# A change to a kernel

A Trainium2 kernel in Tile for eight cores. Each change is traced through the code before it is run; then its result is given, and at the end why.

## The inputs

From the reference program:

~~~python
D_MODEL = 1024
BATCH = 1
SEQ = 512
DEPTH = 1
D_MIX = D_MODEL
D_ATTN = D_MIX // 2
D_SSM = D_MIX - D_ATTN
ATTN_HEADS = 4
ATTN_QK_DIM = D_ATTN // (2 * ATTN_HEADS)
ATTN_V_DIM = D_ATTN // ATTN_HEADS
SSM_GROUP_WIDTH = 16
SSM_GROUPS = D_SSM // SSM_GROUP_WIDTH
SSM_STATE = 64
D_IN_PROJ = 3 * D_ATTN + D_SSM
N_EXPERTS = 32
TOP_K = 4
D_FF = D_MODEL
SWIGLU_LIMIT = 7.0
SWIGLU_ALPHA = 1.702
Q_BLOCK = 128
MOE_BLOCK = 128
RMS_EPS = 1e-6
DT_MIN = 1e-3
DT_MAX = 1e-1
MASK_VALUE = -1e30
kernel_name = 'hybrid_diffattn_s5_moe_block'
~~~

The reference program's inputs, by name, type and shape, before any split over the cores:

~~~text
x: bfloat16 [1, 512, 1024]
c: bfloat16 [1, 1024]
w_ada: bfloat16 [1, 1024, 6144]
b_ada: bfloat16 [1, 6144]
norm1_g: bfloat16 [1, 1024]
w_in: bfloat16 [1, 1024, 2048]
lq1: bfloat16 [1, 64]
lk1: bfloat16 [1, 64]
lq2: bfloat16 [1, 64]
lk2: bfloat16 [1, 64]
subln_g: bfloat16 [1, 128]
ssm_a_re: bfloat16 [1, 32, 64]
ssm_a_im: bfloat16 [1, 32, 64]
ssm_log_dt: bfloat16 [1, 32]
ssm_b_re: bfloat16 [1, 32, 64, 16]
ssm_b_im: bfloat16 [1, 32, 64, 16]
ssm_c_re: bfloat16 [1, 32, 16, 64]
ssm_c_im: bfloat16 [1, 32, 16, 64]
ssm_d: bfloat16 [1, 512]
w_glu: bfloat16 [1, 512, 512]
b_glu: bfloat16 [1, 512]
w_out: bfloat16 [1, 1024, 1024]
norm2_g: bfloat16 [1, 1024]
w_router: bfloat16 [1, 1024, 32]
b_router: bfloat16 [1, 32]
w1: bfloat16 [1, 32, 1024, 2048]
b1: bfloat16 [1, 32, 2048]
w2: bfloat16 [1, 32, 1024, 1024]
b2: bfloat16 [1, 32, 1024]
final_g: bfloat16 [1024]
~~~

## The kernel

This version passes the check below. Parts that the changes do not touch are left out, as marked.

~~~python
import math
import concourse.bass as bass
from concourse import mybir
A8 = ("core_a", "core_b", "hbm")
BF = mybir.dt.bfloat16
F32 = mybir.dt.float32
I32 = mybir.dt.int32
ACT = mybir.ActivationFunctionType
OP = mybir.AluOpType
AX = mybir.AxisListType
GROUPS = [list(range(8))]
NEG = -1.0e30
EPS = 1e-6
LAMBDA_INIT = 0.8 - 0.6 * math.exp(0.0)
def input_shard_spec():
    return {
        "w_ada": (None, None, A8),
        "b_ada": (None, A8),
        "ssm_a_re": (None, A8, None),
        "ssm_a_im": (None, A8, None),
        "ssm_log_dt": (None, A8),
        "ssm_b_re": (None, A8, None, None),
# ... lines 23 to 31 left out
def kernel(tc, ins, outs):
# ... lines 33 to 36 left out
    def sync_dep(later, earlier):
        tc.add_manual_dep(
            later.ins, earlier.ins.name,
            mybir.DependencyInfo(mybir.DependencyClass.Sync, mybir.DependencyReason.DATA),
            reason="pace loads",
        )
    vt, vs = nc.vector.tensor_tensor, nc.vector.tensor_scalar
    stt = nc.vector.scalar_tensor_tensor
# ... lines 45 to 47 left out
    ):
        def psum_maker(pool, sizes):
            def make(dt=F32, tag="b"):
                if dt == F32:
                    return pool.tile([128, 512], F32, name="ps" + tag, tag=tag, bufs=sizes[tag])
                return pool.tile([128, 1024], BF, name="pb" + tag, tag=tag, bufs=sizes[tag])
            return make
        ident = kp.tile([128, 128], BF, name="ident")
        onesf = kp.tile([128, 128], F32, name="onesf")
        onesb = kp.tile([128, 128], BF, name="onesb")
        triu = kp.tile([128, 128], BF, name="triu")
        iotab = kp.tile([128, 128], BF, name="iotab")
        nhalf = kp.tile([128, 8], F32, name="nhalf")
        modT = kp.tile([128, 8, 6], F32, name="modT")
        vecs = kp.tile([128, 97], F32, name="vecs")
        x2h = kp.tile([128, 512], F32, name="x2h")
        g2h = kp.tile([128, 512], F32, name="g2h")
        fgh = kp.tile([128, 512], BF, name="fgh")
        b2x = kp.tile([68, 1024], BF, name="b2x")
        pre = kp.tile([128, 8, 512], BF, name="pre", tag="hall")
# ... lines 68 to 70 left out
        gR = kp.tile([128, 8, 4], F32, name="gR")
        def modvec(i):
            return modT[:].rearrange("p a b -> p (a b)")[:, i * 8:(i + 1) * 8]
        wt = {}
        def weight_in(e, pool):
            a = pool.tile([128, 8, 2048], BF, name="w1t", tag="w1t")
            wt[e, 0] = a
            src = ins["w1"][0, e].rearrange("(k p) f -> p k f", p=128)
            return [(a[:, 2 * c:2 * c + 2, :], src[:, 2 * c:2 * c + 2, :]) for c in range(4)]
        def weight_out(e, pool):
            b = pool.tile([128, 8, 1024], BF, name="w2t", tag="w2t")
            wt[e, 1] = b
            src = ins["w2"][0, e].rearrange("(k p) f -> p k f", p=128)
            return [(b[:, 4 * c:4 * c + 4, :], src[:, 4 * c:4 * c + 4, :]) for c in range(2)]
        def issue(chunks, after=None):
            for dst, src in chunks:
                d = nc.sync.dma_start(out=dst, in_=src)
                if after is not None:
                    sync_dep(d, after)
        ENG = mybir.EngineType
# ... lines 91 to 94 left out
        ):
            pst = psum_maker(ppa, {"a": 4, "b": 2, "c": 1, "y": 1})
            identf = ap.tile([128, 128], F32, name="identf")
            wrt = ap.tile([128, 8, 32], BF, name="wrt")
            brb = ap.tile([128, 32], BF, name="brb")
            brbc = ap.tile([128, 32], F32, name="brbc")
            qTr = ap.tile([128, 256], mybir.dt.float32r, name="qTr")
            kT = ap.tile([128, 512], mybir.dt.float32r, name="kT")
            uT = ap.tile([128, 512], BF, name="uT")
            vN = ap.tile([128, 4, 128], BF, name="vN")
            rx = ap.tile([128, 4], F32, name="rx")
            sp = ap.tile([128, 24, 2], F32, name="sp")
            dt_, are, rr, mag, phi, em, s1, c1, sh_, cm1, nr, ni, den, fr, fi, tA, tB, aim, tC, tD = [sp[:, i, :] for i in range(20)]
            cosT = ap.tile([128, 2, 512], BF, name="cosT")
            sinT = ap.tile([128, 2, 512], BF, name="sinT")
            bT = ap.tile([64, 512], BF, name="bT")
            cT = ap.tile([128, 3, 256], BF, name="cT")
            lamsl = ap.tile([128, 2], F32, name="lamsl")
            cbs = ap.tile([128, 768], BF, name="cbs")
            dsk = ap.tile([128, 1], F32, name="dsk")
            mrow = ap.tile([128, 2, 128], BF, name="mrow")
            g2s = ap.tile([128, 4], BF, name="g2s")
            azS = ap.tile([128, 8, 2, 128], BF, name="azS")
            PI = 3.1415925
            def rsq(out, in_, mean):
                vs(out=out, in0=in_, scalar1=mean, scalar2=EPS, op0=OP.mult, op1=OP.add)
                return nc.gpsimd.tensor_tensor(out=out, in0=out, in1=nhalf[:, 0:out.shape[-1]], op=OP.pow)
            with tc.sbuf_pool(name="p1", bufs=1) as p1:
                rowsC = p1.tile([8, 128], BF, name="rowsC")
                rowsA = p1.tile([6, 128], BF, name="rowsA")
                rowsB = p1.tile([14, 128], BF, name="rowsB", tag="rB")
                rows2 = p1.tile([70, 128], BF, name="rows2")
                ldt = p1.tile([2, 2], BF, name="ldt")
                wada = p1.tile([128, 8, 768], BF, name="wada", tag="wada")
                xs = p1.tile([128, 4, 1024], BF, name="xs", tag="xs")
                win = p1.tile([128, 8, 448], BF, name="win", tag="win")
                bn = p1.tile([128, 2, 2, 16], BF, name="bn")
                cn = p1.tile([128, 2, 64], BF, name="cn")
                lq = p1.tile([1, 4, 64], BF, name="lq")
                wsa = ins["w_ada"][0].rearrange("(k p) f -> p k f", p=128)
                wsrc = ins["w_in"][0].rearrange("(k p) f -> p k f", p=128)
                def load_x(c):
                    return nc.sync.dma_start(out=xs[:, 2 * c:2 * c + 2, :],
                                             in_=ins["x"][0, 256 * c:256 * c + 256].rearrange("(b p) f -> p b f", p=128))
# ... lines 139 to 144 left out
                dmy = p1.tile([128, 8], F32, name="dmy")
# ... lines 146 to 158 left out
                czt = p1.tile([128, 1024], BF, name="cz", tag="junk")
# ... lines 160 to 163 left out
                iotat = p1.tile([128, 512], F32, name="iotat")
                nc.gpsimd.iota(iotat[:], pattern=[[1, 512]], base=0, channel_multiplier=0,
                               allow_small_or_imprecise_dtypes=True)
                m2 = p1.tile([128, 2, 4], F32, name="m2")
# ... lines 168 to 179 left out
                cv = p1.tile([128, 8], F32, name="cv")
                chl = p1.tile([128, 8, 2], BF, name="chl")
                cth = p1.tile([128, 8], F32, name="cth")
# ... lines 183 to 187 left out
                mk = p1.tile([128, 4], F32, name="mk")
                pmk = p1.tile([128, 1], F32, name="pmk")
# ... lines 190 to 195 left out
                def gemv(g, ks):
                    for i in range(6):
                        for k in ks:
                            mi = nc.tensor.matmul(pm_[:, 6 * i + 2 * g:6 * i + 2 * g + 2], lhsT=wada[:, k, i * 128:(i + 1) * 128],
                                                  rhs=chl[:, k, :], start=(k == ks[0]), stop=(k == ks[-1]))
                    return mi
# ... lines 202 to 209 left out
                va = p1.tile([128, 6], F32, name="va")
# ... lines 211 to 218 left out
                phii = p1.tile([128, 2], I32, name="phii")
# ... lines 220 to 223 left out
                ca = p1.tile([128, 2], F32, name="ca")
                cai = p1.tile([128, 2], I32, name="cai")
# ... lines 226 to 235 left out
                vb = p1.tile([128, 14], F32, name="vb")
                ms_ = p1.tile([128, 6], F32, name="ms_")
# ... lines 238 to 245 left out
                slg = p1.tile([1, 128], BF, name="slg", tag="rB")
                late = []
                def load(out, in_):
                    late.append((out, in_))
                load(out=win[:, :, 128:256], in_=wsrc[:, :, bass.ds(hd * 128 + 512, 128)])
                load(out=win[:, :, 0:128], in_=wsrc[:, :, bass.ds(hd * 128, 128)])
                for i, n in enumerate(("ssm_b_re", "ssm_b_im")):
                    load(out=bn[:, i], in_=ins[n][0].rearrange("(j g) p c -> (g p) j c", g=2))
                for i, n in enumerate(("ssm_c_re", "ssm_c_im")):
                    for dup in range(2):
                        load(out=cn[dup * 64:dup * 64 + 64, i, :], in_=ins[n][0].rearrange("g c p -> (g c) p"))
# ... lines 257 to 260 left out
                load(out=rows2[5:69, :], in_=ins["b1"][0].rearrange("e (a p) -> (e a) p", p=128))
                for i, n in enumerate(("lq1", "lk1", "lq2", "lk2")):
                    load(out=lq[0:1, i, :], in_=ins[n][0:1, :])
                load(out=slg[:], in_=ins["subln_g"][0:1, :])
                load(out=n2bc, in_=ins["norm2_g"][0:1, :].to_broadcast([128, 1024]))
                load(out=wglu, in_=ins["w_glu"][0].rearrange("(k p) f -> p k f", p=128))
                wout = ep.tile([128, 8, 1024], BF, name="wout", tag="w2t")
# ... lines 268 to 280 left out
                def table(eng, j, off):
                    cy = p1.tile([128, 512], F32, name="cy", tag="cy", bufs=2)
                    cyi = p1.tile([128, 512], I32, name="cyi", tag="cyi", bufs=2)
                    eng.tensor_scalar(out=cy[:], in0=iotat[:], scalar1=phi[:, j:j + 1], scalar2=off, op0=OP.mult, op1=OP.add)
                    eng.tensor_copy(cyi[:], cy[:])
                    eng.tensor_tensor(out=cy[:], in0=cy[:], in1=cyi[:], op=OP.subtract)
                    cys[j, off] = cy
                def table_sin(j, off):
                    dst = cosT if off else sinT
                    nc.scalar.activation(dst[:, j, :], cys[j, off][:], ACT.Sin, scale=2 * PI)
                xT = p1.tile([128, 8, 512], BF, name="xT", tag="xT")
                a1 = p1.tile([128, 8], F32, name="a1")
                ssx = p1.tile([128, 4], F32, name="ssx")
                wmod = p1.tile([128, 8, 768], BF, name="wmod", tag="wada")
                whi, wlo, whu = wmod[:, :, 0:384], wmod[:, :, 384:640], wmod[:, :, 640:768]
                shl = p1.tile([128, 8, 2], BF, name="shl")
                pu = pst(tag="a")
                def square(b):
                    jk = p1.tile([128, 1024], BF, name="junk", tag="junk")
                    nc.scalar.activation(jk[:], xs[:, b, :], ACT.Square, accum_out=ssx[:, b:b + 1])
                def xpose(b):
                    pt = pst(BF)
                    for k in range(8):
                        nc.tensor.transpose(pt[:, k * 128:(k + 1) * 128], xs[:, b, k * 128:(k + 1) * 128], ident[:])
                    nc.vector.tensor_copy(xT[:, :, b * 128:(b + 1) * 128], pt[:].rearrange("p (k f) -> p k f", k=8))
                pwm = pst(tag="y")
                def warm(n, rhs=None):
                    for _ in range(n):
                        nc.tensor.matmul(pwm[:], lhsT=ident[:], rhs=onesb[:].unsqueeze(1).to_broadcast([128, 4, 128]) if rhs is None else rhs, start=True, stop=True)
                nc.vector.reciprocal(den, den)
                vs(out=tA, in0=em, scalar1=-1.0, scalar2=1.0, op0=OP.mult, op1=OP.add)
                nc.vector.reciprocal(tB, tA)
                stt(out=em, in0=em, scalar=2.0, in1=tB, op0=OP.mult, op1=OP.mult)
                stt(out=cm1, in0=sh_, scalar=-2.0, in1=sh_, op0=OP.mult, op1=OP.mult)
                vt(out=tA, in0=em, in1=c1, op=OP.mult)
                stt(out=ni, in0=em, scalar=1.0, in1=s1, op0=OP.add, op1=OP.mult)
                vt(out=nr, in0=tA, in1=cm1, op=OP.add)
                vt(out=tB, in0=ni, in1=aim, op=OP.mult)
# ... lines 319 to 321 left out
                vt(out=fr, in0=tA, in1=tB, op=OP.add)
                vt(out=fi, in0=tC, in1=tD, op=OP.subtract)
                vt(out=fr, in0=fr, in1=den, op=OP.mult)
                vt(out=fi, in0=fi, in1=den, op=OP.mult)
                bd = p1.tile([128, 4, 64], BF, name="bd")
                nc.vector.memset(bd[:], 0.0)
                warm(3)
                table(nc.gpsimd, 0, 0.0)
                table(nc.gpsimd, 0, 0.25)
                square(0)
                square(1)
# ... lines 333 to 341 left out
                warm(4)
                stt(out=a1[:], in0=modvec(1), scalar=1.0, in1=vb[:, 0:8], op0=OP.add, op1=OP.mult)
                for k in range(8):
                    vs(out=whu[:, k, :].rearrange("p (a f) -> p a f", a=2), in0=win[:, k, 384:448].unsqueeze(1).to_broadcast([128, 2, 64]),
                       scalar1=a1[:, k:k + 1], scalar2=None, op0=OP.mult)
                    if k == 3:
                        rsq(rx[:], ssx[:], 1.0 / 1024)
                table(nc.gpsimd, 1, 0.0)
                table(nc.gpsimd, 1, 0.25)
                for k in range(8):
                    nc.tensor.matmul(pu[:], lhsT=whu[:, k, :], rhs=xT[:, k, :], start=(k == 0), stop=(k == 7))
                nc.vector.tensor_copy(shl[:, :, 0], modvec(0))
                vt(out=shl[:, :, 1], in0=modvec(0), in1=shl[:, :, 0], op=OP.subtract)
                shl2 = ap.tile([128, 8, 2], BF, name="shl2")
                nc.vector.tensor_copy(shl2[:, :, 0], modvec(3))
                vt(out=shl2[:, :, 1], in0=modvec(3), in1=shl2[:, :, 0], op=OP.subtract)
                rdg = p1.tile([128, 4, 128], F32, name="rdg", tag="rdg")
                prb = pst()
# ... lines 360 to 362 left out
                rbc = p1.tile([128, 512], F32, name="rbc")
# ... lines 364 to 370 left out
                def scale_hi(k):
                    nc.scalar.activation(whi[:, k, 0:256], win[:, k, 0:256], ACT.Copy, scale=a1[:, k:k + 1])
                def scale_lo(k):
                    stt(out=wlo[:, k, :], in0=win[:, k, 0:256], scalar=a1[:, k:k + 1], in1=whi[:, k, 0:256],
                        op0=OP.mult, op1=OP.subtract)
                for k in range(6):
                    scale_hi(k)
# ... lines 378 to 381 left out
                xq = p1.tile([128, 8, 256], BF, name="xq", tag="xq")
                nc.vector.tensor_copy(xq[:, :, 0:128], xT[:, :, bass.ds(hf * 128, 128)])
                nc.vector.tensor_copy(xq[:, :, 128:256], xT[:, :, bass.ds(384 - hf * 128, 128)])
                bt = p1.tile([128, 2, 2, 16], F32, name="bt")
# ... lines 386 to 388 left out
                for j in range(2):
                    for g in range(2):
                        rs = slice(g * 64, g * 64 + 64)
                        cs = slice((2 * j + g) * 16, (2 * j + g) * 16 + 16)
                        stt(out=bd[rs, j, cs], in0=bn[rs, 0, j, :], scalar=fr[rs, j:j + 1], in1=bt[rs, j, 0, :],
                            op0=OP.mult, op1=OP.subtract)
                        stt(out=bd[rs, 2 + j, cs], in0=bn[rs, 1, j, :], scalar=fr[rs, j:j + 1], in1=bt[rs, j, 1, :],
                            op0=OP.mult, op1=OP.add)
                qub = p1.tile([128, 2], F32, name="qub")
                uf = p1.tile([128, 512], F32, name="uf", tag="uf")
                nc.vector.tensor_reduce(out=qub[:, 1:2], in_=pb[:, 2:4], axis=AX.X, op=OP.add)
                vt(out=uf[:], in0=pu[:], in1=rbc[:], op=OP.mult)
                vs(out=uT[:], in0=uf[:], scalar1=qub[:, 1:2], scalar2=None, op0=OP.add)
                vt(out=mrow[0:48, 1, :], in0=prow[0:48, 0:128], in1=mrow[0:48, 0, :], op=OP.subtract)
                pq, pk = pst(tag="a"), pst(tag="a")
                bu = [p1.tile([128, 2, 512], BF, name=f"bu{j}", tag="bu", bufs=2) for j in range(2)]
                pbu = {}
                def bu_mm(j, i, tag):
                    pbu[j, i] = pst(tag=tag)
                    nc.tensor.matmul(pbu[j, i][:], lhsT=bT[:, i * 256 + j * 128:i * 256 + (j + 1) * 128],
                                     rhs=uT[0:64, :], start=True, stop=True)
                def bu_copy(j, i):
                    nc.scalar.copy(bu[j][:, i, :], pbu[j, i][:])
                def kq(w, k, first, last):
                    nc.tensor.matmul(pk[:], lhsT=w[:, k, 128:256], rhs=xT[:, k, :], start=first, stop=last)
                    nc.tensor.matmul(pq[:, 0:256], lhsT=w[:, k, 0:128], rhs=xq[:, k, :], start=first, stop=last)
# ... lines 415 to 441 left out
                mma = p1.tile([128, 8, 512], BF, name="mma", tag="xs")
                mm = [mma[:, 0:4, :], mma[:, 4:8, :]]
                ww = [p1.tile([128, 2, 512], BF, name=f"ww{j}", tag="cyi", bufs=2) for j in range(2)]
                zz = [p1.tile([128, 2, 512], BF, name=f"zz{j}", tag=("junk", "rdg")[j]) for j in range(2)]
                def rotate(j, eng):
                    for o, (i, tab) in enumerate(((0, cosT), (1, sinT), (1, cosT), (0, sinT))):
                        eng.tensor_tensor(out=mm[j][:, o, :], in0=bu[j][:, i, :], in1=tab[:, j, :], op=OP.mult)
                        if o % 2:
                            eng.tensor_tensor(out=ww[j][:, o // 2, :], in0=mm[j][:, o - 1, :], in1=mm[j][:, o, :],
                                              op=OP.add if o == 1 else OP.subtract)
                def scan(j, i):
                    nc.vector.tensor_tensor_scan(out=zz[j][:, i, :], data0=mag[:, j:j + 1].to_broadcast([128, 512]),
                                                 data1=ww[j][:, i, :], initial=0.0, op0=OP.mult, op1=OP.add)
                PR = ((cosT, 0, 0), (sinT, 0, 2), (sinT, 1, 1), (cosT, 1, 2))
                def emit(j, i, eng):
                    tab, z, cm = PR[i]
                    pr = p1.tile([128, 512], BF, name="pr", tag="pr", bufs=4)
                    eng.tensor_tensor(out=pr[:], in0=zz[j][:, z, :], in1=tab[:, j, :], op=OP.mult)
                    return pr, cm
                def accum(j, i, prc):
                    nc.tensor.matmul(py[:], lhsT=cT[:, prc[1], j * 128:(j + 1) * 128], rhs=prc[0][:],
                                     start=(j == 0 and i == 0), stop=(j == 1 and i == 3))
                rotate(1, nc.gpsimd)
                rotate(0, nc.vector)
                scan(0, 0)
                for k in range(8):
                    nc.scalar.activation(whi[:, k, 256:384], win[:, k, 256:384], ACT.Copy, scale=a1[:, k:k + 1])
                vbc = p1.tile([128, 128], F32, name="vbc")
                nc.scalar.copy(vbc[:], pb[:, 128:256])
                cbd = p1.tile([128, 4, 128], BF, name="cbd")
                for i in range(2):
                    for j in range(2):
                        for g in range(2):
                            nc.scalar.activation(cbd[:, 2 * i + j, g * 64:g * 64 + 64], cn[:, i, :], ACT.Copy,
                                                 scale=mk[:, 2 * j + g:2 * j + g + 1])
                lp = p1.tile([1, 2, 64], F32, name="lp", tag="lps")
                ls = p1.tile([1, 4], F32, name="ls")
                vt(out=lp[:], in0=lq[0:1, 0:4:2, :], in1=lq[0:1, 1:4:2, :], op=OP.mult)
                nc.vector.tensor_reduce(out=ls[:, 0:2], in_=lp[:], axis=AX.X, op=OP.add)
                nc.scalar.activation(ls[:, 2:4], ls[:, 0:2], ACT.Exp)
                nc.vector.tensor_reduce(out=qub[:, 0:1], in_=pb[:, 0:2], axis=AX.X, op=OP.add)
                qT = p1.tile([128, 512], F32, name="qT", tag="uf")
                vt(out=qT[:, 0:128], in0=pq[:, 0:128], in1=rbc[:, bass.ds(hf * 128, 128)], op=OP.mult)
# ... lines 485 to 492 left out
                mbc = p1.tile([128, 3, 1024], F32, name="mbc", tag="wada")
                g1bc, s2bc, a2bc = mbc[:, 0, :], mbc[:, 1, :], mbc[:, 2, :]
                def rowcast_mm(i, half, tag="b"):
                    pr_ = pst(tag=tag)
                    for q in range(4):
                        r = i * 8 + half * 4 + q
                        sel = (ident[:, r:r + 1] if i < 5 else g2s[:, q:q + 1]).to_broadcast([128, 128])
                        for hl in range(2):
                            nc.tensor.matmul(pr_[:, q * 128:(q + 1) * 128], lhsT=sel, rhs=mrow[:, hl, :],
                                             start=(hl == 0), stop=(hl == 1))
                    return pr_
                def rowcast_out(i, half, dst, pr_):
                    sl = slice(half * 512, half * 512 + 512)
                    if i == 4:
                        nc.scalar.activation(dst[:, sl], pr_[:], ACT.Copy, bias=1.0)
                    else:
                        nc.scalar.copy(dst[:, sl], pr_[:])
                units = [(1, 4, 0), (1, 4, 1), (0, 2, 0), (0, 2, 1)]
                dn = {s: ap.tile([128, 8], F32, name=f"dn{s}") for s in range(2)}
                pes, pscs = {}, {}
                pea = p1.tile([128, 4, 512], BF, name="pea", tag="xq")
                def score(s, nk, m):
                    rs = slice(m * 64, m * 64 + 64)
                    psc = pst(tag="a")
                    nc.tensor.matmul(psc[:, 0:nk * 128], lhsT=qTr[rs, s * 128:(s + 1) * 128], rhs=kT[rs, 0:nk * 128],
                                     start=True, stop=False)
                    nc.tensor.matmul(psc[:, (nk - 2) * 128:nk * 128], lhsT=ident[:], rhs=cbs[:, s * 512:s * 512 + 256],
                                     start=False, stop=True)
                    pscs[s, m] = psc
                def warm_to(tile, n):
                    for _ in range(n):
                        nc.tensor.matmul(tile[:], lhsT=ident[:], rhs=onesb[:].unsqueeze(1).to_broadcast([128, 4, 128]),
                                         start=True, stop=True)
                def rowmax(s, nk, m):
                    d = dn[s]
                    nc.vector.tensor_reduce(out=d[:, m:m + 1], in_=pscs[s, m][:, 0:nk * 128], axis=AX.X, op=OP.max)
                    vs(out=d[:, 2 + m:3 + m], in0=d[:, m:m + 1], scalar1=-0.125, scalar2=None, op0=OP.mult)
                def expo(s, nk, m):
                    d = dn[s]
                    pe_ = pea[:, 2 * s + m, :]
                    nc.scalar.activation(pe_[:, 0:nk * 128], pscs[s, m][:, 0:nk * 128], ACT.Exp, scale=0.125,
                                         bias=d[:, 2 + m:3 + m], accum_out=d[:, 4 + m:5 + m])
                    pes[s, m] = pe_
                poss = {}
                def weigh(s, nk, m):
                    if m == 0:
                        poss[s] = pst(tag="a")
                    ptp = pst(BF)
                    pe_ = pes[s, m]
                    for kb in range(nk):
                        nc.tensor.transpose(ptp[:, kb * 128:(kb + 1) * 128], pe_[:, kb * 128:(kb + 1) * 128], ident[:])
                    pT = p1.tile([128, 512], BF, name="pT", tag="pT", bufs=2)
                    nc.scalar.copy(pT[:, 0:nk * 128], ptp[:, 0:nk * 128])
                    return pT
                def weigh_mm(s, nk, m, pT):
                    for kb in range(nk):
                        nc.tensor.matmul(poss[s][:, m * 128:(m + 1) * 128], lhsT=pT[:, kb * 128:(kb + 1) * 128],
                                         rhs=vN[:, kb, :], start=(kb == 0), stop=(kb == nk - 1))
# ... lines 551 to 564 left out
                for u in units[2:]:
                    rowmax(*u)
                    expo(*u)
                vt(out=ls[:, 0:1], in0=ls[:, 2:3], in1=ls[:, 3:4], op=OP.subtract)
                vs(out=ls[:, 0:1], in0=ls[:, 0:1], scalar1=LAMBDA_INIT, scalar2=None, op0=OP.add)
                slf = p1.tile([1, 128], F32, name="slf", tag="lps")
                vs(out=slf[:], in0=slg[:], scalar1=1.0 - LAMBDA_INIT, scalar2=None, op0=OP.mult)
                for b in range(4):
                    stt(out=vN[:, b, :], in0=pv[:, b * 128:(b + 1) * 128], scalar=rx[:, b:b + 1], in1=vbc[:],
                        op0=OP.mult, op1=OP.add)
                pT0 = weigh(*units[0])
# ... lines 576 to 592 left out
                scan(1, 1)
                j0 = [emit(0, i, nc.gpsimd) for i in range(4)]
                accum(0, 0, j0[0])
                accum(0, 1, j0[1])
# ... lines 597 to 601 left out
                accum(0, 3, j0[3])
                j1 = [emit(1, i, nc.gpsimd) for i in range(1)] + [emit(1, i, nc.vector) for i in range(1, 4)]
                weigh_mm(*units[2], pT2)
                weigh_mm(*units[3], pT3)
# ... lines 606 to 610 left out
                def combine(s):
                    d = dn[s]
                    po = poss[s]
                    o1 = ap.tile([128, 128], F32, name="o1", tag="o1", bufs=2)
                    nc.scalar.activation(o1[:], po[:, 128:256], ACT.Copy, scale=d[:, 7:8])
                    poss_of[id(o1)], dscale[id(o1)] = po[:, 0:128], d[:, 6:7]
                    oss = ap.tile([128, 4], F32, name="oss", tag="oss", bufs=2)
                    ojk = ap.tile([128, 128], BF, name="ojk", tag="ojk", bufs=2)
                    return o1, oss, ojk
                def combine_sq(o1, oss, ojk):
                    stt(out=o1[:], in0=poss_of[id(o1)], scalar=dscale[id(o1)], in1=o1[:], op0=OP.mult, op1=OP.subtract)
                    nc.scalar.activation(ojk[:], o1[:], ACT.Square, accum_out=oss[:, 0:1])
                def place_a(s, o1, oss, ojk):
                    on = ap.tile([128, 128], BF, name="on", tag="on", bufs=2)
                    vs(out=on[:], in0=o1[:], scalar1=oss[:, 2:3], scalar2=None, op0=OP.mult)
                    pto = pst(BF, tag="b")
                    nc.tensor.transpose(pto[:, 0:128], on[:], ident[:])
                    return pto
                def place_b(s, pto):
                    oT = ap.tile([128, 128], BF, name="oT", tag="oT", bufs=2)
                    vs(out=oT[:], in0=pto[:, 0:128], scalar1=lamsl[:, 1:2], scalar2=None, op0=OP.mult)
                    dst = azS[:, bass.ds(hf * 2, 2), 0, :] if s == 0 else azS[:, bass.ds(6 - hf * 2, 2), 0, :]
                    nc.vector.tensor_copy(dst, oT[:].unsqueeze(1).to_broadcast([128, 2, 128]))
# ... lines 634 to 638 left out
                yf = p1.tile([128, 512], F32, name="yf", tag="uf")
                yq = p1.tile([128, 512], F32, name="yq", tag="cy", bufs=2)
                HS = [slice(0, 256), slice(256, 512)]
                rsq(c1_[1][:, 2:3], c1_[1][:, 0:1], 1.0 / 128)
                for sl in HS:
                    stt(out=yf[:, sl], in0=uT[:, sl], scalar=dsk[:, 0:1], in1=py[:, sl], op0=OP.mult, op1=OP.add)
                    nc.scalar.activation(yq[:, sl], yf[:, sl], ACT.Square)
                rsq(c0_[1][:, 2:3], c0_[1][:, 0:1], 1.0 / 128)
                def yq_poly(sl):
                    vs(out=yq[:, sl], in0=yq[:, sl], scalar1=0.044715, scalar2=1.0, op0=OP.mult, op1=OP.add)
                    vt(out=yq[:, sl], in0=yq[:, sl], in1=yf[:, sl], op=OP.mult)
                    nc.scalar.activation(yq[:, sl], yq[:, sl], ACT.Tanh, scale=math.sqrt(2.0 / math.pi))
                def zout(i):
                    sl = HS[i]
                    for h in range(2):
                        stt(out=zS4[:, 2 * i:2 * i + 2, h, :], in0=yq[:, sl].rearrange("p (b f) -> p b f", b=2), scalar=1.0,
                            in1=yf[:, sl].rearrange("p (b f) -> p b f", b=2), op0=OP.add, op1=OP.mult)
                yq_poly(HS[0])
# ... lines 657 to 686 left out
                for h in range(2):
                    nc.gpsimd.tensor_tensor(out=a2bc[:, h * 512:h * 512 + 512], in0=a2bc[:, h * 512:h * 512 + 512],
                                            in1=n2bc[:, h * 512:h * 512 + 512], op=OP.mult)
                azw = p1.tile([128, 8, 448], BF, name="azR", tag="win")
                azR = azw[:].rearrange("p a b -> p (a b)")[:, 0:2048].rearrange("p (r t f) -> p r t f", r=8, t=2)
                with tc.collective(replica_groups=GROUPS, shared_outs=[azR], sems=1) as cc:
# ... lines 693 to 695 left out
                    cc.wait_inc(cc.sems[0], inc, acquire=[azR])
                azi = nc.gpsimd.memset(dmy[:, 0:1], 0.0)
                issue(e0[4:6] + e1a[0:2], azi)
                acb = p1.tile([128, 8, 512], BF, name="acb", tag="xs")
# ... lines 700 to 703 left out
                bgh = ap.tile([128, 4], F32, name="bgh")
# ... lines 705 to 710 left out
                for t in range(4):
                    pg = pst(tag="c" if t % 2 else "y")
                    for k in range(4):
                        nc.tensor.matmul(pg[:, 0:128], lhsT=wglu[:, k, t * 128:(t + 1) * 128], rhs=zc[:, k, :],
                                         start=(k == 0), stop=(k == 3))
                    nc.scalar.activation(tg[:, t, :], pg[:, 0:128], ACT.Tanh, scale=0.25, bias=bgh[:, t:t + 1])
                    stt(out=so[:, t, :], in0=tg[:, t, :], scalar=1.0, in1=zh[:, t, :], op0=OP.add, op1=OP.mult)
                for n in range(2):
                    for k in range(4):
# ... lines 720 to 725 left out
                x2t = p1.tile([128, 2048], F32, name="x2t", tag="xT")
                x2, hTf = x2t[:, 0:1024], x2t[:, 1024:2048]
                s2 = ap.tile([128, 4], F32, name="s2")
                hbr = hb
                pth = [pst(BF), pst(BF)]
                hT = p1.tile([128, 2, 512], BF, name="hT", tag="junk")
                plg = pst(tag="c")
                pwm = pst(tag="y")
                lg = ap.tile([128, 32], F32, name="lg")
                SLS = [slice(0, 512), slice(512, 1024)]
                for n in range(2):
                    vt(out=x2[:, SLS[n]], in0=pmx[n][:], in1=g1bc[:, SLS[n]], op=OP.mult)
                    vt(out=x2[:, SLS[n]], in0=x2[:, SLS[n]], in1=xb[:, SLS[n]], op=OP.add)
                    if n == 0:
                        nc.scalar.activation(hTf[:, SLS[0]], x2[:, SLS[0]], ACT.Square, accum_out=s2[:, 0:1])
                    (nc.gpsimd, nc.vector)[n].tensor_tensor(out=a2bc[:, SLS[n]], in0=x2[:, SLS[n]], in1=a2bc[:, SLS[n]], op=OP.mult)
                    nc.scalar.copy(hbr[:, SLS[n]], a2bc[:, SLS[n]])
                    warm_to(pwm, 2 if n else 8)
                    for k in range(4):
                        nc.tensor.transpose(pth[n][:, k * 128:(k + 1) * 128], hbr[:, n * 512 + k * 128:n * 512 + (k + 1) * 128], ident[:])
                stt(out=hTf[:, SLS[1]], in0=x2[:, SLS[1]], scalar=1.0, in1=x2[:, SLS[1]], op0=OP.mult, op1=OP.mult,
                    accum_out=s2[:, 1:2])
                vt(out=s2[:, 2:3], in0=s2[:, 0:1], in1=s2[:, 1:2], op=OP.add)
# ... lines 749 to 754 left out
                warm_to(pwm, 13)
                stt(out=lg[:], in0=plg[:, 0:32], scalar=s2[:, 3:4], in1=brbc[:], op0=OP.mult, op1=OP.add)
                m8 = ap.tile([128, 8], F32, name="m8")
                nm = ap.tile([128, 4], F32, name="nm")
                nc.vector.max(out=m8[:], in_=lg[:])
                vs(out=nm[:, 0:1], in0=m8[:, 0:1], scalar1=-1.0, scalar2=None, op0=OP.mult)
                eg = ap.tile([128, 32], F32, name="eg")
                gt = ap.tile([128, 32], F32, name="gt")
                nc.scalar.activation(eg[:], lg[:], ACT.Exp, bias=nm[:, 0:1])
                stt(out=hs, in0=a2bc[:, bass.ds(hf * 512, 512)], scalar=s2[:, 3:4], in1=s2bc[:, bass.ds(hf * 512, 512)],
                    op0=OP.mult, op1=OP.add)
                stt(out=gt[:], in0=lg[:], scalar=m8[:, 3:4], in1=eg[:], op0=OP.is_ge, op1=OP.mult, accum_out=nm[:, 1:2])
                nc.vector.reciprocal(nm[:, 2:3], nm[:, 1:2])
                vs(out=gt[:], in0=gt[:], scalar1=nm[:, 2:3], scalar2=None, op0=OP.mult)
                hall = kp.tile([128, 8, 512], BF, name="hall", tag="hall")
                with tc.collective(replica_groups=GROUPS, shared_outs=[gR[:], hall[:]], sems=2) as cc:
# ... lines 771 to 774 left out
                    cc.wait_inc(cc.sems[1], inc1, acquire=[gR[:]])
                hi_ = nc.gpsimd.memset(dmy[:, 0:1], 0.0)
                issue(e1a[2:3], hi_)
                vs(out=b2x[64:68, :], in0=b2x[64:68, :], scalar1=2.0, scalar2=None, op0=OP.mult)
# ... lines 779 to 782 left out
        ):
            pst = psum_maker(ppm, {"a": 4, "b": 3, "c": 1})
            G = mp.tile([128, 4, 4], F32, name="G")
            Gh = mp.tile([128, 16], F32, name="Gh")
            Mb = mp.tile([128, 5, 4], BF, name="Mb")
# ... lines 788 to 802 left out
            posm = mp.tile([128, 4, 4], F32, name="posm")
            pmf = posm[:].rearrange("p a b -> p (a b)")
            stt(out=pmf, in0=ppos[:, 0:16], scalar=1.0, in1=Mb[:, 0:4, :].rearrange("p a b -> p (a b)"), op0=OP.add, op1=OP.mult)
            vs(out=pmf, in0=pmf, scalar1=-1.0, scalar2=None, op0=OP.add)
            cf = mp.tile([128, 4], F32, name="cf")
            nb = mp.tile([128, 4], F32, name="nb")
            nbi = mp.tile([128, 4], I32, name="nbi")
            cum = mp.tile([128, 4], F32, name="cum")
            ovf = mp.tile([128, 24], F32, name="ovf")
            ovs = mp.tile([128, 24], F32, name="ovs")
            ovt = mp.tile([128, 24], F32, name="ovt")
            ovi = mp.tile([1, 32], I32, name="ovi")
            iof = mp.tile([128, 24], F32, name="iof")
            nc.gpsimd.iota(iof[:], pattern=[[1, 24]], base=0, channel_multiplier=0, allow_small_or_imprecise_dtypes=True)
            vs(out=cf[:], in0=pcn[:, 0:4], scalar1=-128.0, scalar2=0.0, op0=OP.add, op1=OP.max)
            vs(out=cf[:], in0=cf[:], scalar1=31.5, scalar2=1.0 / 64, op0=OP.add, op1=OP.mult)
# ... lines 819 to 826 left out
            for t in range(4):
                vs(out=ovt[:], in0=iof[:], scalar1=cum[:, t:t + 1], scalar2=None, op0=OP.is_ge)
                vt(out=ovf[:], in0=ovf[:], in1=ovt[:], op=OP.add)
                stt(out=ovs[:], in0=ovt[:], scalar=nb[:, t:t + 1], in1=ovs[:], op0=OP.mult, op1=OP.add)
            nc.vector.memset(ovi[:], 0)
            vs(out=ovi[0:1, 0:24], in0=ovf[0:1, :], scalar1=3.0, scalar2=None, op0=OP.min)
            nc.vector.tensor_copy(ovi[0:1, 25:26], cum[0:1, 3:4])
            b1u = mp.tile([128, 4, 16], F32, name="b1u")
            b1g = mp.tile([128, 4, 16], F32, name="b1g")
            nc.gpsimd.tensor_copy(b1g[:].rearrange("p a b -> p (a b)"), vecs[:, 33:97])
            nc.gpsimd.tensor_scalar(out=b1u[:].rearrange("p a b -> p (a b)"), in0=vecs[:, 33:97], scalar1=1.0, scalar2=None, op0=OP.add)
            PT = [mp.tile([128, 512], BF, name=f"PT{e}") for e in range(4)]
            CW = ((0, 320), (320, 192))
            rsX = [mp.tile([128, 8, w], BF, name=f"rsX{c}") for c, (_, w) in enumerate(CW)]
            def combine(c, b, terms, done):
                o, w = CW[c]
                for n in ((0,), (1,)) if c == 0 else ((0, 1),):
                    pc = pst(tag="a")
                    for i, (pt_, y_, K) in enumerate(terms):
                        nc.tensor.matmul(pc[:, 0:w * len(n)], lhsT=pt_[0:K, b * 128:(b + 1) * 128],
                                         rhs=y_[0:K, :].rearrange("p (n f) -> p n f", n=2)[:, n[0]:n[-1] + 1, o:o + w],
                                         start=(i == 0), stop=(i == len(terms) - 1))
                    done(c, slice(2 * b + n[0], 2 * b + n[-1] + 1), pc[:, 0:w * len(n)])
            for c in range(2):
                nc.gpsimd.memset(rsX[c][:], 0.0)
            ys = [mp.tile([128, 1024], BF, name=f"ys{e}") for e in range(4)]
            idf = mp.tile([128, 64], F32, name="idf")
            nc.vector.tensor_copy(idf[:], ident[:, 0:64])
            def dispatch(pcol, gcol, PTe, N, M=None, rows=False):
                oh = mp.tile([128, 4, 128], BF, name="oh", tag="oh", bufs=2)
                og = mp.tile([128, 4, 128], BF, name="og", tag="og", bufs=2)
                xg = mp.tile([128, 8, 128], BF, name="xg", tag="xg", bufs=2)
                for b in range(4):
                    vs(out=oh[:, b, 0:N], in0=iotab[:, 0:N], scalar1=pcol(b), scalar2=None, op0=OP.is_equal)
                for half in range(2):
                    px = pst()
                    if rows:
# ... lines 864 to 866 left out
                        xr = mp.tile([128, 512], BF, name="xr", tag="tt", bufs=2)
# ... lines 868 to 881 left out
                M = M or N
# ... lines 883 to 889 left out
            def hidden(xg, w1e, bg, bu_, N, rows=False):
                hte = mp.tile([128, 8, 128], BF, name="hte", tag="hte", bufs=2)
                for half in range(2):
                    pga, pup = pst(tag="a"), pst(tag="a")
                    if rows:
                        for z, pz in enumerate((pga, pup)):
# ... lines 896 to 900 left out
                            sr = mp.tile([128, 512], F32, name="sr", tag="ga", bufs=2)
# ... lines 902 to 912 left out
                    ga = mp.tile([128, 512], F32, name="ga", tag="ga", bufs=2)
                    up = mp.tile([128, 512], BF, name="up", tag="up", bufs=2)
                    tt = mp.tile([128, 512], BF, name="tt", tag="tt", bufs=2)
                    for q in range(4):
# ... lines 917 to 919 left out
                        vs(out=up[:, sl], in0=pup[:, sl], scalar1=bu_(f), scalar2=8.0, op0=OP.add, op1=OP.min)
                    nc.scalar.activation(tt[:, 0:4 * N], ga[:, 0:4 * N], ACT.Tanh, scale=0.851)
                    stt(out=ga[:, 0:4 * N], in0=tt[:, 0:4 * N], scalar=1.0, in1=ga[:, 0:4 * N], op0=OP.add, op1=OP.mult)
                    stt(out=hte[:, half * 4:half * 4 + 4, 0:N], in0=up[:, 0:4 * N].rearrange("p (a b) -> p a b", a=4), scalar=-6.0,
                        in1=ga[:, 0:4 * N].rearrange("p (a b) -> p a b", a=4), op0=OP.max, op1=OP.mult)
                return hte
            def output(hte, w2e, yse, N):
                for n in range(2):
                    py_ = pst()
                    for f in range(8):
                        nc.tensor.matmul(py_[0:N, :], lhsT=hte[:, f, 0:N], rhs=w2e[:, f, n * 512:(n + 1) * 512],
                                         start=(f == 0), stop=(f == 7))
                    if n == 0:
                        nc.vector.tensor_copy(yse[0:N, n * 512:(n + 1) * 512], py_[0:N, :])
                    else:
                        nc.scalar.copy(yse[0:N, n * 512:(n + 1) * 512], py_[0:N, :])
            GhV = Gh[:].rearrange("p (b e) -> p b e", e=4)
            SPE, DVE = mybir.EngineType.SP, mybir.EngineType.DVE
            def over_in(i, er, PTo, M=None):
                pm1 = mp.tile([128, 4], F32, name="pm1", tag="pm1")
                gm1 = mp.tile([128, 4], F32, name="gm1", tag="gm1")
                bgo = mp.tile([128, 16], F32, name="bgo", tag="bgo")
                buo = mp.tile([128, 16], F32, name="buo", tag="buo")
                sto = mp.tile([128, 1], F32, name="sto", tag="sto")
                nc.vector.tensor_copy(sto[:], ovs[:, 0:1] if i is None else ovs[:, bass.ds(i, 1)])
                nc.vector.tensor_copy(pm1[:].unsqueeze(2), posm[:, :, bass.ds(er, 1)])
                vs(out=pm1[:], in0=pm1[:], scalar1=sto[:, 0:1], scalar2=None, op0=OP.subtract)
                nc.vector.tensor_copy(gm1[:].unsqueeze(2), GhV[:, :, bass.ds(er, 1)])
                nc.vector.tensor_copy(bgo[:].unsqueeze(1), b1g[:, bass.ds(er, 1), :])
# ... lines 949 to 951 left out
            def load_over(ereg, w1o, w2o):
                for h in range(2):
                    for g in range(2):
                        cs = slice(g * 1024 + h * 512, g * 1024 + h * 512 + 512)
                        nc.sync.dma_start(out=w1o[:, :, cs],
                                          in_=ins["w1"][0, bass.ds(ereg, 1)].rearrange("o (k p) f -> p (o k) f", p=128)[:, :, cs])
                for h in range(2):
                    nc.sync.dma_start(
                        out=w2o[:, :, h * 512:(h + 1) * 512],
                        in_=ins["w2"][0, bass.ds(ereg, 1)].rearrange("o (k p) f -> p (o k) f", p=128)[:, :, h * 512:(h + 1) * 512])
            with tc.sbuf_pool(name="ep3", bufs=1, reuse_waits="tile") as ep3:
                xg0 = dispatch(lambda b: posm[:, b, 0:1], lambda b: GhV[:, b, 0:1], PT[0], 128)
                w1x = ep3.tile([128, 8, 2048], BF, name="w1t", tag="w1t")
                w2x = ep3.tile([128, 8, 1024], BF, name="w2t", tag="w2t")
                n_over = nc.values_load(ovi[0:1, 25:26], min_val=0, max_val=24)
                with tc.For_i(1, n_over, 1) as it:
                    er = nc.values_load(ovi[0:1, bass.ds(it, 1)], min_val=0, max_val=3)
                    PTx = mp.tile([128, 512], BF, name="PTx", tag="PT4")
                    yx = mp.tile([128, 1024], BF, name="yx", tag="ys4")
# ... lines 971 to 974 left out
                    def add_over(c, sl, pc):
                        rx_ = rsX[c][:, sl, :].rearrange("p a b -> p (a b)")
                        vt(out=rx_, in0=pc, in1=rx_, op=OP.add)
                    for c in range(2):
                        for b in range(4):
                            combine(c, b, [(PTx, yx, 64)], add_over)
                ys.append(mp.tile([128, 1024], BF, name="ys4", tag="ys4"))
                li = nc.gpsimd.memset(ys[4][96:97, 0:2], 0.0)
                issue(e1a[3:4] + weight_out(1, ep), li)
                issue(weight_in(2, ep3) + weight_out(2, ep3), li)
                e_first = nc.values_load(ovi[0:1, 0:1], min_val=0, max_val=3, engines=[SPE, DVE])
                PT.append(mp.tile([128, 512], BF, name="PT4", tag="PT4"))
                nc.gpsimd.tensor_copy(ys[4][64:68, :], b2x[64:68, :])
                units = []
                units.append((xg0, lambda f: b1g[:, 0, f:f + 1], lambda f: b1u[:, 0, 8 + f:9 + f]))
                for e in range(5):
                    N = 128 if e < 4 else 64
                    if e == 3:
                        issue(weight_in(3, ep) + weight_out(3, ep))
                    if e == 4:
                        wt[4, 0] = ep.tile([128, 8, 2048], BF, name="w1t", tag="w1t")
                        wt[4, 1] = ep.tile([128, 8, 1024], BF, name="w2t", tag="w2t")
                        load_over(e_first, wt[4, 0], wt[4, 1])
                    xg_, bg_, bu__ = units[e]
                    hte_ = hidden(xg_, wt[e, 0], bg_, bu__, N)
                    if e > 0:
                        output(*prev)
                    if e < 3:
                        x = dispatch(lambda b: posm[:, b, e + 1:e + 2], lambda b: GhV[:, b, e + 1:e + 2], PT[e + 1], 128)
                        units.append((x, (lambda f, e=e: b1g[:, e + 1, f:f + 1]), (lambda f, e=e: b1u[:, e + 1, 8 + f:9 + f])))
                    elif e == 3:
                        x, bgo, buo = over_in(None, e_first, PT[4], 68)
                        units.append((x, (lambda f: bgo[:, f:f + 1]), (lambda f: buo[:, 8 + f:9 + f])))
                    prev = (hte_, wt[e, 1], ys[e], N)
                output(*prev)
            with tc.sbuf_pool(name="tl", bufs=1, reuse_waits="tile") as tp:
                rsS = [tp.tile([128, 8, w], BF, name=f"rsS{c}") for c, (_, w) in enumerate(CW)]
                rsR = [tp.tile([128, 8, w], BF, name=f"rsR{c}") for c, (_, w) in enumerate(CW)]
                def add_all(c, sl, pc):
                    vt(out=rsS[c][:, sl, :].rearrange("p a b -> p (a b)"), in0=pc,
                       in1=rsX[c][:, sl, :].rearrange("p a b -> p (a b)"), op=OP.add)
                for c in range(2):
                    for b in range(4):
                        combine(c, b, [(PT[e], ys[e], 128 if e < 4 else 68) for e in range(5)], add_all)
                x3 = tp.tile([128, 512], F32, name="x3")
                ssq = tp.tile([128, 4], F32, name="ssq")
                jk2 = tp.tile([128, 512], BF, name="jk2")
                fs = [tp.tile([128, w + 2 * c], BF, name=f"fs{c}") for c, (_, w) in enumerate(CW)]
                fR = [tp.tile([128, 8, w + 2 * c], BF, name=f"fR{c}") for c, (_, w) in enumerate(CW)]
                with tc.collective(replica_groups=GROUPS, shared_outs=[rsR[0][:], rsR[1][:]], sems=2) as cc:
                    inc = [cc.remote_dma_broadcast_einops(rsR[c][:], rsS[c][:], remote_sem=cc.sems[c],
                                                          rearrange="R p S f -> S p R f") for c in range(2)]
                    for c in range(2):
                        cc.wait_inc(cc.sems[c], inc[c], acquire=[rsR[c][:]])
                for c, (o, w) in enumerate(CW):
                    sl = slice(o, o + w)
                    pf = pst()
                    for r in range(8):
                        nc.tensor.matmul(pf[:, 0:w], lhsT=ident[:], rhs=rsR[c][:, r, :], start=(r == 0), stop=(r == 7))
                    vt(out=x3[:, sl], in0=pf[:, 0:w], in1=g2h[:, sl], op=OP.mult)
                    vt(out=x3[:, sl], in0=x3[:, sl], in1=x2h[:, sl], op=OP.add)
                    nc.scalar.activation(jk2[:, sl], x3[:, sl], ACT.Square, accum_out=ssq[:, c:c + 1])
                    vt(out=fs[c][:, 0:w], in0=x3[:, sl], in1=fgh[:, sl], op=OP.mult)
                rt = tp.tile([128, 4], F32, name="rt")
                nc.scalar.activation(rt[:, 0:1], ssq[:, 1:2], ACT.Sqrt)
                vt(out=ssq[:, 2:3], in0=ssq[:, 0:1], in1=ssq[:, 1:2], op=OP.add)
                nc.vector.tensor_copy(fs[1][:, 192:193], ssq[:, 2:3])
                vt(out=fs[1][:, 193:194], in0=ssq[:, 2:3], in1=fs[1][:, 192:193], op=OP.subtract)
                with tc.collective(replica_groups=GROUPS, shared_outs=[fR[0][:], fR[1][:]], sems=2) as cc:
                    inc = [cc.remote_dma_broadcast_einops(fR[c][:], fs[c][:], remote_sem=cc.sems[c], repeat="R p f -> S p R f")
                           for c in range(2)]
                    for c in range(2):
                        cc.wait_inc(cc.sems[c], inc[c], acquire=[fR[c][:]])
                sf = tp.tile([128, 3, 4], F32, name="sf")
                fR4 = [fR[c][:].rearrange("p (b h) f -> p b h f", h=2) for c in range(2)]
                nc.vector.tensor_reduce(out=sf[:, 0, :], in_=fR4[1][:, :, :, 192:194], axis=AX.XY, op=OP.add)
                vs(out=sf[:, 1, :], in0=sf[:, 0, :], scalar1=1.0 / 1024, scalar2=EPS, op0=OP.mult, op1=OP.add)
                nc.scalar.activation(rt[:], sf[:, 1, :], ACT.Sqrt)
                nc.vector.reciprocal(sf[:, 2, :], rt[:])
                of = tp.tile([128, 4, 2, 512], BF, name="of")
                ov = outs[0][0].rearrange("(b p) f -> p b f", p=128)
                def scaled(eng, b, c):
                    o, w = CW[c]
                    if eng is nc.vector:
                        vs(out=of[:, b, :, o:o + w], in0=fR4[c][:, b, :, 0:w], scalar1=sf[:, 2, b:b + 1], scalar2=None, op0=OP.mult)
                    else:
                        nc.scalar.activation(of[:, b, :, o:o + w], fR4[c][:, b, :, 0:w], ACT.Copy, scale=sf[:, 2, b:b + 1])
                for c in range(2):
                    scaled(nc.scalar, 3, c)
                for b in range(3):
                    for c in range(2):
                        scaled(nc.vector, b, c)
                for b, eng in ((0, nc.sync), (1, nc.scalar), (3, nc.sync), (2, nc.scalar)):
                    eng.dma_start(out=ov[:, b], in_=of[:, b].rearrange("p h f -> p (h f)"))
~~~

## The check

Each version is built for the chip and then run in the instruction-level simulator with its race detector on. The run must end, and the outputs must be finite and agree with the reference within bounds. A version can fail by a data race, a semaphore race, a deadlock, NaN or inf, wrong values, a read of memory that it has not written, or a refusal by the build. The simulator fills memory that was never written with NaN and refuses most reads of bytes that still belong to an earlier tile. Tile gives a tile its slot at its first write; tiles of one tag take their slots in the order in which the code first writes them, while other ready work may be reordered; a deadlock over slots is found when the kernel is built.

## Change 1, to the kernel above

~~~diff
--- before.py
+++ after.py
@@ -1017,15 +1017,17 @@
                     for b in range(4):
                         combine(c, b, [(PT[e], ys[e], 128 if e < 4 else 68) for e in range(5)], add_all)
                 x3 = tp.tile([128, 512], F32, name="x3")
-                ssq = tp.tile([128, 4], F32, name="ssq")
+                epsc = tp.tile([128, 1], F32, name="epsc")
+                nc.gpsimd.memset(epsc[:], EPS)
                 jk2 = tp.tile([128, 512], BF, name="jk2")
-                fs = [tp.tile([128, w + 2 * c], BF, name=f"fs{c}") for c, (_, w) in enumerate(CW)]
-                fR = [tp.tile([128, 8, w + 2 * c], BF, name=f"fR{c}") for c, (_, w) in enumerate(CW)]
+                fs = [tp.tile([128, w + 4 * c], BF, name=f"fs{c}") for c, (_, w) in enumerate(CW)]
+                fR = [tp.tile([128, 8, w + 4 * c], BF, name=f"fR{c}") for c, (_, w) in enumerate(CW)]
                 with tc.collective(replica_groups=GROUPS, shared_outs=[rsR[0][:], rsR[1][:]], sems=2) as cc:
                     inc = [cc.remote_dma_broadcast_einops(rsR[c][:], rsS[c][:], remote_sem=cc.sems[c],
                                                           rearrange="R p S f -> S p R f") for c in range(2)]
                     for c in range(2):
                         cc.wait_inc(cc.sems[c], inc[c], acquire=[rsR[c][:]])
+                ssq = fs[1][:, 192:196].bitcast(F32)
                 for c, (o, w) in enumerate(CW):
                     sl = slice(o, o + w)
                     pf = pst()
@@ -1037,9 +1039,6 @@
                     vt(out=fs[c][:, 0:w], in0=x3[:, sl], in1=fgh[:, sl], op=OP.mult)
                 rt = tp.tile([128, 4], F32, name="rt")
                 nc.scalar.activation(rt[:, 0:1], ssq[:, 1:2], ACT.Sqrt)
-                vt(out=ssq[:, 2:3], in0=ssq[:, 0:1], in1=ssq[:, 1:2], op=OP.add)
-                nc.vector.tensor_copy(fs[1][:, 192:193], ssq[:, 2:3])
-                vt(out=fs[1][:, 193:194], in0=ssq[:, 2:3], in1=fs[1][:, 192:193], op=OP.subtract)
                 with tc.collective(replica_groups=GROUPS, shared_outs=[fR[0][:], fR[1][:]], sems=2) as cc:
                     inc = [cc.remote_dma_broadcast_einops(fR[c][:], fs[c][:], remote_sem=cc.sems[c], repeat="R p f -> S p R f")
                            for c in range(2)]
@@ -1047,9 +1046,8 @@
                         cc.wait_inc(cc.sems[c], inc[c], acquire=[fR[c][:]])
                 sf = tp.tile([128, 3, 4], F32, name="sf")
                 fR4 = [fR[c][:].rearrange("p (b h) f -> p b h f", h=2) for c in range(2)]
-                nc.vector.tensor_reduce(out=sf[:, 0, :], in_=fR4[1][:, :, :, 192:194], axis=AX.XY, op=OP.add)
-                vs(out=sf[:, 1, :], in0=sf[:, 0, :], scalar1=1.0 / 1024, scalar2=EPS, op0=OP.mult, op1=OP.add)
-                nc.scalar.activation(rt[:], sf[:, 1, :], ACT.Sqrt)
+                nc.vector.tensor_reduce(out=sf[:, 0, :], in_=fR4[1][:, :, :, 192:196].bitcast(F32), axis=AX.XY, op=OP.add)
+                nc.scalar.activation(rt[:], sf[:, 0, :], ACT.Sqrt, scale=1.0 / 1024, bias=epsc[:, 0:1])
                 nc.vector.reciprocal(sf[:, 2, :], rt[:])
                 of = tp.tile([128, 4, 2, 512], BF, name="of")
                 ov = outs[0][0].rearrange("(b p) f -> p b f", p=128)
@@ -1064,5 +1062,8 @@
                 for b in range(3):
                     for c in range(2):
                         scaled(nc.vector, b, c)
-                for b, eng in ((0, nc.sync), (1, nc.scalar), (3, nc.sync), (2, nc.scalar)):
+                o, w = CW[0]
+                nc.sync.dma_start(out=ov[:, 0].rearrange("p (h f) -> p h f", h=2)[:, :, 0:w], in_=of[:, 0, :, 0:w])
+                nc.scalar.dma_start(out=ov[:, 0].rearrange("p (h f) -> p h f", h=2)[:, :, w:512], in_=of[:, 0, :, w:512])
+                for b, eng in ((1, nc.sync), (3, nc.scalar), (2, nc.sync)):
                     eng.dma_start(out=ov[:, b], in_=of[:, b].rearrange("p h f -> p (h f)"))
~~~

### Trace

**Step 1. The diff, hunk by hunk.**
- Hunk 1a: tile `ssq` [128, 4] F32 goes; `epsc` [128, 1] F32 arrives in pool `tl`, filled by `nc.gpsimd.memset(epsc[:], EPS)`.
- Hunk 1b: `fs[1]` grows from 194 to 196 bf16 columns and `fR[1]` from [128, 8, 194] to [128, 8, 196]; `fs[0]` and `fR[0]` stay at 320 because `4 * c` is 0.
- Hunk 1c: `ssq` becomes the view `fs[1][:, 192:196].bitcast(F32)`.
- Hunk 2: the add, the copy and the subtract that built a bf16 high and low part are removed.
- Hunk 3: the reduce reads `fR4[1][:, :, :, 192:196].bitcast(F32)`; the scale and the epsilon move from a Vector instruction into the Sqrt activation.
- Hunk 4: block 0 is stored by two DMAs; blocks 1, 3 and 2 are stored by sync, scalar and sync.

**Step 2. Space.** `fs[1]` grows by 4 bytes per partition and `fR[1]` by 8 x 4 = 32; `epsc` replaces the 16-byte `ssq`. Even with padding the growth is tens of bytes, so no sum is needed.

**Step 3. Does the F32 view fit the bytes?** Columns 192:196 of bf16 start at byte 384 and span 8 bytes, which is two fp32 values. 384 is a multiple of 4, and a row of `fs[1]` is 392 bytes, also a multiple of 4. The Trainium skill's SBUF page requires an operand to start at a multiple of its element size; tile padding keeps the base aligned, so `ssq[:, 0:1]` at 384 and `ssq[:, 1:2]` at 388 are legal. The view has shape [128, 2], and the only indices still used are `c` = 0 and 1. No use of `ssq[:, 2:3]` survives hunk 2.

**Step 4. Who writes `fs[1]` before the send?**
Trip c = 0 (o = 0, w = 320): the Square writes `accum_out=ssq[:, 0:1]`, bytes 384..387 of `fs[1]`; the Vector product writes `fs[0][:, 0:320]`.
Trip c = 1 (o = 320, w = 192): the Square writes bytes 388..391; the product writes `fs[1][:, 0:192]`, bytes 0..383.
Together these are all 392 bytes. The Vector and Scalar writes do not overlap. Could the accumulator add onto unwritten NaN? The former `ssq` was also a fresh, unfilled tile, and the ScalarE tables page describes the output as the sum of fp32 results along the free dimension held in the engine's accumulator; nothing in SBUF is read. Each trip has its own column, so neither overwrites the other.

**Step 5. What waits went with the removed block?** Previously Vector read both Scalar sums and the broadcast depended on Vector's last write. Now the broadcast of `fs[1][:]` depends directly on two Scalar accumulator writes and one Vector write. All go through the one tile, and the source access covers the whole of it, so Tile records a dependency on each writer. Could the tracker mistake the fp32 view for other columns? Even then its range would lie inside `fs[1]`, and the whole-tile read covers it. The early `nc.scalar.activation(rt[:, 0:1], ssq[:, 1:2], ACT.Sqrt)` reads the second sum after its Scalar writer; it is a same-engine read after write, ordered by Tile's tracking. Its result is overwritten later by the full `rt[:]`.

**Step 6. The transfer.** `remote_dma_broadcast_einops(fR[c][:], fs[c][:], ..., repeat="R p f -> S p R f")` has f = 196 on both sides for c = 1 and 320 for c = 0. Source and destination are both bf16, so no cast is asked for and bits travel unchanged. Semaphores: `sems=2`, one per c, with `inc[c]` returned by the call, so the wait uses the call's own count. `acquire=[fR[c][:]]` still covers the whole destination.

Is a raw fp32 low half dangerous when it is carried as bf16? Any 16-bit pattern may occur, and bits 14..7 are all ones in about 1 of 256 uniform patterns. With 2 low halves on 128 partitions, about one such halfword per core would look like bf16 NaN or inf. No arithmetic instruction reads those columns as bf16: the reduce uses the fp32 view, and `scaled` reads only `fR4[c][:, b, :, 0:w]` with w = 192. The value is harmless unless something inspects DMA payloads by declared dtype. The printed check does not say that it does, so this stays a residual doubt.

**Step 7. The receiving view.** `fR[1]` has 8 slots of 196; `"p (b h) f -> p b h f"` with h = 2 gives steps 392 and 196 in bf16 elements, 196 and 98 in fp32. All are even, as is the partition row of 8 x 196 = 1568, so the bitcast yields [128, 4, 2, 2]. Reducing XY removes h and the pair, leaving [128, 4] for `sf[:, 0, :]` in fp32. For b = 0 the sum covers slots 0 and 1, both fp32 partials each; for b = 3, slots 6 and 7. That is 512 + 512 squared elements, and the former high + low reduce had the same meaning. Four fp32 additions into an fp32 output are not low-precision accumulation.

**Step 8. The activation.** The ScalarE page gives `func(scale * in + bias)`, so the result is sqrt(sum / 1024 + EPS), equal to the removed Vector line followed by Sqrt. The bias `epsc[:, 0:1]` is a [128, 1] per-partition pointer, written by the GpSimd memset into SBUF, which GpSimd may write. Tile orders the memset before the Scalar read. The input is nonnegative and EPS is positive, so `reciprocal(sf[:, 2, :], rt[:])` is finite. `sf[:, 1, :]` is now neither written nor read. All four columns of `rt` are rewritten before the reciprocal.

**Step 9. The stores.** `o, w = CW[0]` gives w = 320. `ov[:, 0]` is [128, 1024]; split with h = 2 it is [128, 2, 512]. The first DMA writes h columns 0:320 from `of[:, 0, :, 0:320]`, the second 320:512 from `of[:, 0, :, 320:512]`; shapes are [128, 2, 320] and [128, 2, 192] on both sides, disjoint and complete. Their writers are `scaled(nc.vector, 0, 0)` and `scaled(nc.vector, 0, 1)`. Blocks 1, 3 and 2 follow once each, so all four are stored. The partition stays in dim 0 and the last dim is contiguous. Runs of 384 bytes fall under 512, for which the DMA page names a read-modify-write and loss of line rate. Does it endanger the neighbouring 640-byte runs in flight? The page lists it under the minimum for line rate, and the named bytes are disjoint, so no overlap arises in the accesses as written. Reassigning `o` and `w` cannot disturb `scaled`, which has its own locals and has already been called.

**Step 10. Weighing.** No certain fault was found. The riskiest new access is the broadcast of `fs[1][:]` with fp32 sums inside a bf16 tile: its bytes are completed by `accum_out=ssq[:, c:c + 1]` for both c, and the reader recovers them through `192:196].bitcast(F32)`. The remaining doubts are a finite check on DMA payloads and the builder's treatment of a size-changing bitcast; neither is shown to fail. The forecast is a pass.

Verdict before the run: it passes the check (chance of passing: 80 in 100).

### Result

The version produced NaN or inf.

~~~text
concourse.bass_interp.WorkerFailure: Worker process crashed during simulation: 3 (exit code 1), 5 (exit code 1), 8 (exit code 1)
Worker 3 raised bass_rust.NonfiniteError: fs1_2789 has 1 nan elements, 0.003985969387755102%
(The other workers' errors are in this exception's `raised`, and on stderr.)
~~~

## Trying a fix

Step 6 names the mechanism but leaves it a doubt. Worker 3's `fs1_2789` has 1 NaN in 128 x 196 = 25088 bf16 elements, 0.003986%: a raw half of a sum in 192:196, read as bf16 by the broadcast of `fs[1]`. The send needs an fp32 view.

~~~diff
--- before.py
+++ after.py
@@ -1040,9 +1040,11 @@
                 rt = tp.tile([128, 4], F32, name="rt")
                 nc.scalar.activation(rt[:, 0:1], ssq[:, 1:2], ACT.Sqrt)
-                with tc.collective(replica_groups=GROUPS, shared_outs=[fR[0][:], fR[1][:]], sems=2) as cc:
-                    inc = [cc.remote_dma_broadcast_einops(fR[c][:], fs[c][:], remote_sem=cc.sems[c], repeat="R p f -> S p R f")
+                fsV = [fs[0][:], fs[1][:].bitcast(F32)]
+                fRV = [fR[0][:], fR[1][:].bitcast(F32)]
+                with tc.collective(replica_groups=GROUPS, shared_outs=fRV, sems=2) as cc:
+                    inc = [cc.remote_dma_broadcast_einops(fRV[c], fsV[c], remote_sem=cc.sems[c], repeat="R p f -> S p R f")
                            for c in range(2)]
                     for c in range(2):
-                        cc.wait_inc(cc.sems[c], inc[c], acquire=[fR[c][:]])
+                        cc.wait_inc(cc.sems[c], inc[c], acquire=[fRV[c]])
                 sf = tp.tile([128, 3, 4], F32, name="sf")
                 fR4 = [fR[c][:].rearrange("p (b h) f -> p b h f", h=2) for c in range(2)]
~~~

The payload becomes 98 fp32 values of the same 392 bytes: two are the sums, and 96 are pairs of products. Each pair takes its exponent from a finite bf16 upper half, so it is finite. Space, semaphores and later readers stay as they were. The risks are a check by the tile's own dtype, or a collective that refuses bitcast views; the activation and reduce already got such views past the build, so a pass is likely. Chance of passing: 82 in 100.

The patched version was refused by the build.

~~~text
(TensorTensor: I-370)Source Kernel "test_kernel:timed_kernel"File "kernel.py",line 286 [INTERNAL_ERROR] [NCC_IBIR766] Instruction I-370 (TensorTensor) cannot run on engine Pool: the Pool engine does not support a mixed int/float TensorTensor (in0=float32, in1=int32). This is an instruction-specific engine requirement. Please check if the opcode is allowed to run on this engine with this exact instruction configuration. - Please open a support ticket at https:/issues/new. You may also be able to obtain more information using the 'XLA_IR_DEBUG' and 'XLA_HLO_DEBUG' environment variables.
~~~

### A second try, on top of the first

The run no longer reports a nonfinite `fs1`, but the build's refusal ends it, so it does not show the fp32 send running through. The new message concerns a line that neither the change nor the first patch touched. `I-370` is a TensorTensor on Pool at line 286 with `in0=float32, in1=int32`; counted in the listing, this is the subtract in `table`. It reads `cy`, an F32 tile, and `cyi`, an I32 tile, and the printed calls pass `nc.gpsimd`. A repair can give Pool two float operands with the same values. Converting `cyi` into its own bytes through an F32 view needs no tile and keeps the engine. No other printed Pool TensorTensor mixes int and float.

~~~diff
--- before.py
+++ after.py
@@ -284,5 +284,7 @@
                     eng.tensor_scalar(out=cy[:], in0=iotat[:], scalar1=phi[:, j:j + 1], scalar2=off, op0=OP.mult, op1=OP.add)
                     eng.tensor_copy(cyi[:], cy[:])
-                    eng.tensor_tensor(out=cy[:], in0=cy[:], in1=cyi[:], op=OP.subtract)
+                    cyf = cyi[:].bitcast(F32)
+                    eng.tensor_copy(cyf, cyi[:])
+                    eng.tensor_tensor(out=cy[:], in0=cy[:], in1=cyf, op=OP.subtract)
                     cys[j, off] = cy
                 def table_sin(j, off):
~~~

The copy reads and writes each 4-byte word at its own address, and the subtract then sees float32 twice with the same integers, so the tables keep their values. Space and slots do not change, and Tile orders the three accesses to `cyi`. The remaining risks are a further refusal behind this one, on a left-out Pool line or on the bitcast send, and a builder that dislikes the in-place conversion. Chance of passing: 73 in 100.

The patched version passed the check.

The run confirms that the fp32 views of the send and the converted subtract build and simulate cleanly; it was not run on a chip. The first patch only retypes the same bytes, so it quiets the simulator's NaN check and changes nothing in what is sent; the second gives Pool two floats; the first alone was refused by the build, the second was not tested alone, and no part of the change is given up. Change 1's version held the subtract refused later, as does the kernel that passed, which is unexplained.

## Why change 1 failed

The rule comes from the first message and the stated check: a nonfinite element, in the type by which an access reads it, can stop the run, also where no arithmetic uses it. Before the change, the high and low parts were genuine bf16 values.

The second rule is as the build's message puts it for this subtract (in0=float32, in1=int32): the Pool engine does not support a mixed int/float TensorTensor, though the kernel that passed holds the same subtract.

On a chip only the checker objects: the push asks for no cast, a plain DMA copies bytes, and the receiver reads the columns back as F32 (not run there).

The trace in hindsight. Step 6 went wrong. It counted "about one such halfword per core", then set it aside as "a residual doubt" because "No arithmetic instruction reads those columns as bf16". It held that the printed check does not say that DMA payloads are inspected by dtype. The printed broadcast itself takes `fs[c][:]`, a bf16 tile, over all 196 columns, and the printed check lists NaN or inf among the failures without limiting it to arithmetic or to the outputs. With about one bad halfword expected per core and eight cores, a pass needed luck on every core. Step 10 then kept it among the remaining doubts and gave 80, against the trace's own count.

The passing kernel was the hint. It kept `ssq` in F32 and converted with `nc.vector.tensor_copy(fs[1][:, 192:193], ssq[:, 2:3])`, so only numeric bf16 values entered the tile. The patched version keeps the raw sums and sends them through an fp32 view instead.

Step 10's other doubt, the size-changing bitcast, did no harm: the patched version still uses it and passed. The refused subtract in `table` lay outside the diff, in a kernel that had passed, so the trace had no cause to look there.

One small slip: the reduce in step 7 sums four partials, which is three additions. Steps 3, 5 and 9 hold.

To carry over. When a change packs fp32 bits into a bf16 tile by bitcast, check every access that still uses the bf16 type, DMA sources included, and count how many low halves could look like NaN or inf to the simulator.
